# Two layers of differential attention, convolution, pooling and gated feed-forward

A Trainium2 kernel in raw Bass, and a series of changes to it. Each change is traced through the code, then its result is given.

The kernel streams weight pieces through a ring of `RING` = 4 slots: the sync engine loads `raw`, the scalar engine rounds it into `whi`, the vector engine puts the remainder into `wlo`, and the tensor engine multiplies both halves into eight PSUM banks. Each engine runs its own program for both layers, and hooks added with `at(idx, ...)` run when that engine reaches piece `idx`. The hooks carry attention for eight heads, a depthwise convolution, pooled windows, norms and the gated network. Semaphores that are never reset order the engines; most waits inside the layers are a per-layer base such as `l * NH` plus a count. After the last layer the result is scaled per token in `xt` and stored to `outT`.

## The inputs

The reference program's inputs, by name, type and shape:

~~~text
x: float32 [1, 256, 2048]
norm_mix: float32 [2, 2048]
w_in: float32 [2, 2048, 4608]
lam_q1: float32 [2, 64]
lam_k1: float32 [2, 64]
lam_q2: float32 [2, 64]
lam_k2: float32 [2, 64]
diff_head_gain: float32 [2, 8, 128]
pool_w: float32 [2, 4, 128, 128]
pool_scale: float32 [2, 512]
conv_dw_w: float32 [2, 31, 512]
conv_dw_b: float32 [2, 512]
conv_ln_g: float32 [2, 512]
conv_ln_b: float32 [2, 512]
conv_pw_w: float32 [2, 512, 512]
conv_pw_b: float32 [2, 512]
w_out: float32 [2, 2048, 2048]
norm_ffn: float32 [2, 2048]
w_ffn_in: float32 [2, 2048, 11008]
ffn_conv_w: float32 [2, 3, 5504]
ffn_conv_b: float32 [2, 5504]
w_ffn_out: float32 [2, 5504, 2048]
final_norm: float32 [2048]
~~~

## The kernel

This version passes the check below. Parts that the changes do not touch are left out, as marked.

~~~python
import math
LAYERS = 2
DM = 2048
S = 256
P = 128
KC = DM // P
NH = 8
HALF = 64
CHUNK = 64
FF = 5504
FC = FF // P
POOL_WINDOWS = (2, 4, 8, 16)
CONV_K = 31
PAD = CONV_K - 1
NT = 4
RING = 4
PB = 8
PIECE = PB * P
A_COLS = (3584, 4096, 2048, 0, 1024, 512, 1536, 2560, 3072)
CV, CG, V0, Q0, K0, Q1, K1, V1, PO = range(9)
A_TILES = (4, 4, 2, 4, 4, 4, 4, 2, 4)
A_BANKS = ((0, 1, 2, 3), (5, 6, 7, 0), (4, 5), (1, 2, 3, 0), (4, 5, 6, 7), (1, 2, 3, 0), (1, 2, 3, 0), (2, 3), (0, 1, 2, 3))
B_CHUNKS = (0, 1, 12, 13, 2, 3, 14, 15, 8, 9, 10, 11, 4, 5, 6, 7)
CJ = FC // NT
CR = FC - CJ * NT
DP = (FC + 1) // 2
# ... lines 27 to 29 left out
CT = C0 + CJ * 16
D0 = CT + 12
PIECES = D0 + 4 * DP
assert PIECES % RING == 0
TA = [sum(A_TILES[:g]) for g in range(9)]
TB = sum(A_TILES)
TC = TB + 16
TT = TC + CJ * 8
TD = TT + 2 * NT
TILES = TD + 16
CREDIT = 8
DONE0, SLOT0 = 1, 1
LO0 = 1
P_NF, P_NN, P_HG, P_PS, P_DW = 0, 16, 32, 40, 44
P_DB = P_DW + 4 * CONV_K
P_LG, P_LB, P_PB = P_DB + 4, P_DB + 8, P_DB + 12
P_FF = P_DB + 16
P_LI = P_FF + 4 * FC
NPAR = P_LI + 2
P_LAM = NPAR
K_ND, K_ID, K_ON, K_IC = 0, 256, 384, 512
NCON = K_IC + 4 * 16
HEAD_SCALE = {g: tuple(2.0 ** (h + i + 1) for i in range(4)) for g, h in ((Q0, 0), (Q1, 4))}
SCORE_AT = (41, 44, 47, 50, 57, 60, 62, 65)
VALUES_AT = (47, 50, 53, 56, 64, 66, 68, 71)
LN_AT = 61
TAPS_AT = dict(zip(range(19, 60), (4, 4, 3, 4, 4, 3, 4, 4, 3, 4, 4, 3, 4, 3, 0, 2, 4, 4, 3, 4, 4, 3, 0, 3, 3, 2, 4, 3, 1, 3,
                                   0, 0, 2, 3, 0, 4, 4, 3, 0, 4, 6)))
assert sum(TAPS_AT.values()) == (CONV_K - 1) * NT
WARM = 9
COLS = NT * P
FRONT = 3 * COLS
FIRST_X = 4
X_PARTS = ((0, 2), (2, 2), (4, 2), (6, 2), (8, 4), (12, 4))
def group_ends():
    ends = [(g * 8 + 7, TA[g] + A_TILES[g] - 1) for g in range(9)]
    ends += [(B0 + 8 * g + 7, TB + 4 * g + 3) for g in range(4)]
    for j in range(CJ):
        ends += [(C0 + 16 * j + 7, TC + 8 * j + 3), (C0 + 16 * j + 15, TC + 8 * j + 7)]
    ends += [(CT + 5, TT + NT - 1), (CT + 11, TT + 2 * NT - 1)]
    ends += [(D0 + DP * g + DP - 1, TD + 4 * g + 3) for g in range(4)]
    return ends
ENDS = dict(group_ends())
SLOT_INCS = PIECES - len(ENDS)
def slot_count(idx):
    return idx + 1 - sum(1 for e in ENDS if e <= idx)
def lam_init(l):
    return 0.8 - 0.6 * math.exp(-0.3 * l)
STEPS = {"dve": 235, "loop": 5, "pool": 5}
SEEN = {}
def program(nc, xT, wstream, params, lamv, consts, poolw, pww, gain_rows, outT):
# ... lines 81 to 84 left out
    ALU, ACT, AX = mybir.AluOpType, mybir.ActivationFunctionType, mybir.AxisListType
    ctx = ExitStack()
    with ctx:
        def sb(name, shape, dt=f32, where=ctx):
            return where.enter_context(nc.sbuf_tensor(name, shape, dt))
        def sem(name):
            return ctx.enter_context(nc.semaphore(name))
# ... lines 92 to 119 left out
        with ExitStack() as mixers:
# ... lines 121 to 127 left out
            E = sb("E", [P, 2, 2, 3 * P], f32, mixers)
# ... lines 129 to 142 left out
        ps = [ctx.enter_context(nc.psum_tensor(f"bank{b}", [P, 512], f32)) for b in range(8)]
        S0, S1, AT = ps[4], ps[5], ps[6]
        OUT = AT[:, 0:S]
        MISC = ps[7][:, 0:S]
        PWISE = (ps[7][:, 0:S], ps[7][:, S:2 * S])
        POOLED = [ps[4][:, 0:S], ps[5][:, 0:S], MISC, ps[6][:, 0:S]]
        HEADS = POOLED
        lam_all = E[:, 0].rearrange("p m k -> p (m k)")
        lam_in, lam_prod = lam_all[:, 0:256], lam_all[:, 256:384]
        quarter_of = [y[:], gt[:, :, 0:S], qT[:, 0:4, :], kT[:, 0:4, :]]
        dist, ident, ones = con[:, K_ND:K_ND + S], con[:, K_ID:K_ID + P], con[:, K_ON:K_ON + P]
        raw_landed = [sem(f"raw_landed{s}") for s in range(RING)]
        hi_ready = sem("hi_ready")
        lo_ready = sem("lo_ready")
# ... lines 157 to 223 left out
        token_squared = sem("token_squared")
        token_summed, token_rms, token_rstd = sem("token_summed"), sem("token_rms"), sem("token_rstd")
        front_scaled = [sem(f"front_scaled{t}") for t in range(2)]
        back_scaled = sem("back_scaled")
        dve_step = sem("dve_step")
        pool_step = sem("pool_step")
        stored = [sem(f"stored{q}") for q in range(4)]
        HALVES = 28 + 2 * FC
        HC = 28
        DVE_STEPS, DVE_LOOP = STEPS["dve"], STEPS["loop"]
        POOL_STEPS = STEPS["pool"]
        FFG = CJ + 1
        class Steps:
            def __init__(self, eng, s):
                self.eng, self.sem, self.base, self.n = eng, s, 0, 0
            def rebase(self, base):
                self.base, self.n = base, 0
            def step(self, ins):
                ins.then_inc(self.sem, 1)
                self.n += 1
            def settle(self, back=0):
                self.eng.wait_ge(self.sem, self.base + self.n - back)
        block = ctx.enter_context(nc.Block())
        @block.sync
        def _(sp):
            sp.dma_start(par[:, P_NN:P_NN + KC], params[LAYERS][:, 0:KC]).then_inc(gain_loaded, 16)
            sp.dma_start(raw[:, 0, 0:PIECE // 2], wstream[0, :, 0:PIECE // 2]).then_inc(half_landed, 16)
            sp.dma_start(raw[:, 0, PIECE // 2:], wstream[0, :, PIECE // 2:]).then_inc(raw_landed[0], 16)
            def load_x(part):
                c, n = X_PARTS[part]
                sp.dma_start(x[:, c:c + n, :], xT[:, c:c + n, :]).then_inc(x_loaded[part], 16)
            for s in range(1, RING):
                load_x(s)
                sp.dma_start(raw[:, s, :], wstream[s, :, :]).then_inc(raw_landed[s], 16)
            for part in (4, 5):
                load_x(part)
            def load(r, s):
                sp.wait_ge(lo_ready, r * RING + (s - RING + 1) + LO0)
                sp.dma_start(raw[:, s, :], wstream[bass.ds(r * RING + s, 1), :, :]
                             .rearrange("o p c -> p (o c)")).then_inc(raw_landed[s], 16)
            with sp.Fori(1, LAYERS * PIECES // RING) as r:
                for s in range(RING):
                    load(r, s)
            for s in range(2):
                load(LAYERS * PIECES // RING, s)
            for t in range(2):
                sp.wait_ge(front_scaled[t], 1)
                sp.dma_start(outT[:, t, 0:FRONT], xt[:, t, 0:FRONT]).then_inc(stored[t], 16)
            for t in range(2):
                sp.wait_ge(back_scaled, t + 1)
                sp.dma_start(outT[:, t, FRONT:DM], xt[:, t, FRONT:DM]).then_inc(stored[2 + t], 16)
            for q in range(4):
                sp.wait_ge(stored[q], 16)
        @block.scalar
        def _(act):
            def gain_hi(c, gains):
                nc.scalar.activation(xg[:, c, 0:S], x[:, c, :], ACT.Copy,
                                     scale=par[:, gains + c:gains + c + 1]).then_inc(xhi_ready, 1)
            def high_half(s, a, b, done):
                nc.scalar.activation(whi[:, s, a:b], raw[:, s, a:b], ACT.Copy).then_inc(done, 1)
            act.dma_start(x[:, 0:2, :], xT[:, 0:2, :]).then_inc(x_loaded[0], 16)
            act.wait_ge(evacuated, CREDIT)
            nc.scalar.activation(credit[:, 0:1], eps[:, 0:1], ACT.Copy)
            act.wait_ge(gain_loaded, 16)
            act.wait_ge(x_loaded[0], 16)
            gain_hi(0, P_NN)
            act.wait_ge(half_landed, 16)
            high_half(0, 0, PIECE // 2, half_hi)
            gain_hi(1, P_NN)
            act.wait_ge(raw_landed[0], 16)
            high_half(0, PIECE // 2, PIECE, hi_ready)
            act.wait_ge(raw_landed[1], 16)
            high_half(1, 0, PIECE, hi_ready)
            act.wait_ge(x_loaded[1], 16)
            gain_hi(2, P_NN)
            gain_hi(3, P_NN)
            act.dma_start(con[:], consts).then_inc(consts_loaded, 16)
            for l in range(LAYERS):
                hidden = hidden_of[l]
                def hi(idx, rel, count=None):
                    s = rel % RING
                    act.wait_ge(raw_landed[s], (l * (PIECES // RING) + (idx - s) // RING + 1) * 16
                                if isinstance(idx, int) else count[2])
                    if isinstance(idx, int):
# ... lines 308 to 316 left out
                    else:
                        act.wait_ge(slot_free, count[1])
                    nc.scalar.activation(whi[:, s, :], raw[:, s, :], ACT.Copy).then_inc(hi_ready, 1)
                def halves(tile, banks, scales=(1.0,) * NT):
                    for i, b in enumerate(banks):
                        act.wait_ge(acc_done, l * TILES + tile + i + 1 + DONE0)
                        nc.scalar.activation(half[:, i, :], ps[b][:, S:2 * S], ACT.Copy,
                                             scale=scales[i]).then_inc(half_ready, 1)
                def halves_a(g):
                    before = {CV: None, CG: TA[CG], Q0: None, K0: TA[K0], Q1: TA[Q1], K1: TA[K1], PO: TA[K1] + 4}[g]
# ... lines 327 to 331 left out
                def residual_hi(g, tile, gains):
                    for i in range(NT):
                        c = 4 * g + i
                        act.wait_ge(evacuated, l * TILES + tile + i + 1 + CREDIT)
                        gain_hi(c, gains)
                def rms(n):
                    act.wait_ge(stat_done, l * 2 + n + 1)
                    w = S + 2 if n == 0 else S
                    nc.scalar.activation(rstd[:, 0:w], ps[4][:, 0:w], ACT.Sqrt, bias=eps[:, 0:1],
                                         scale=1.0 / DM).then_inc(rms_ready, 1)
                def square_quarter(n, q):
                    if n:
                        act.wait_ge(evacuated, l * TILES + TB + 4 * q + 4 + CREDIT)
                    nc.scalar.activation(quarter_of[q], x[:, 4 * q:4 * q + 4, :], ACT.Square).then_inc(quarter_squared, 1)
                hooks = {}
                def at(idx, fn, *args):
                    hooks.setdefault(idx, []).append((fn, args))
                def run(a, b):
                    for idx in range(a, b):
                        hi(idx, idx)
                        for fn, args in hooks.get(idx, ()):
                            fn(*args)
                def load_params():
                    act.wait_ge(evacuated, l * TILES + CREDIT)
                    act.wait_ge(xg_ready, l * 32 + KC)
                    act.dma_start(par[:, 0:NPAR], params[bass.ds(l, 1)].rearrange("o p n -> p (o n)")) \
                        .then_inc(params_loaded, 16)
                def load_lam():
                    act.dma_start(lam_in, lamv[bass.ds(l, 1)].partition_broadcast(P)).then_inc(lam_loaded, 16)
                def load_pointwise():
                    act.dma_start(pw_sb[:], pww[bass.ds(l, 1)].rearrange("o p c n -> p (o c) n")) \
                        .then_inc(pointwise_landed, 16)
                def load_poolw():
                    act.dma_start(poolw_sb[:], poolw[bass.ds(l, 1)].rearrange("o p c n -> p (o c) n")) \
                        .then_inc(poolw_landed, 16)
                def lam_exps():
                    act.wait_ge(params_loaded, (l + 1) * 16)
                    act.wait_ge(lam_dots, l + 1)
                    nc.scalar.activation(sm[:, 0, 0:2], mx[:, 0, 0:2], ACT.Exp).then_inc(lam_exp, 1)
                def sigmoid():
                    act.wait_ge(gate_scaled, l + 1)
                    nc.scalar.activation(half[:], half[:], ACT.Sigmoid).then_inc(gated, 1)
                def ln_square():
                    act.wait_ge(centred, l + 1)
                    nc.scalar.activation(y[:], gt[:, :, 0:S], ACT.Square).then_inc(squared, 1)
                def ln_std():
                    act.wait_ge(lnsq_done, l + 1)
                    nc.scalar.activation(y[:, 0, :], MISC, ACT.Sqrt, bias=eps[:, 1:2],
                                         scale=1.0 / (4 * P)).then_inc(lnstd_ready, 1)
                def swish():
                    act.wait_ge(normed, l + 1)
                    for i in range(4):
                        nc.scalar.activation(gt[:, i, 0:S], gt[:, i, 0:S], ACT.Silu, bias=par[:, P_LB + i:P_LB + i + 1],
                                             scale=par[:, P_LG + i:P_LG + i + 1]).then_inc(swish_ready, 1)
                def pw_hi(i):
                    act.wait_ge(pw_done, l * 2 + i // 2 + 1)
                    nc.scalar.activation(mix[:, 12 + i, 0:S], PWISE[i % 2], ACT.Identity,
                                         bias=par[:, P_PB + i:P_PB + i + 1]).then_inc(chi_ready, 1)
                def exps(h):
                    act.wait_ge(max_ready, 4 * (l * NH + h + 1))
                    for b in range(2):
                        for m in range(2):
                            e = E[:, h % 2, m, b * P:P + 2 * P * b]
                            nc.scalar.activation(e, e, ACT.Exp, bias=mx[:, h, 2 * b + m:2 * b + m + 1], scale=-1.0,
                                                 accum_out=sm[:, h, 2 * b + m:2 * b + m + 1]).then_inc(exp_ready, 1)
                def copy_attT(h):
                    act.wait_ge(attT_done, l * NH + h + 1)
                    if h:
                        act.wait_ge(head_done, l * NH + h)
                    nc.scalar.activation(attT[:], AT[:, 0:3 * P], ACT.Copy).then_inc(attT_ready, 1)
                def evac_v(g):
                    act.wait_ge(rstd_ready, l * 2 + 1)
                    hd = 0 if g == V0 else 4 * P
                    for t in range(2):
                        act.wait_ge(acc_done, l * TILES + TA[g] + t + 1 + DONE0)
                        nc.scalar.activation(v[:, t, hd:hd + 4 * P], ps[A_BANKS[g][t]][:], ACT.Copy,
                                             scale=rstd[:, S + t:S + t + 1]).then_inc(evacuated, 1)
                def first_taps():
                    act.wait_ge(params_loaded, (l + 1) * 16)
                    act.wait_ge(glu_ready, l + 1)
                    for i in range(NT):
                        nc.scalar.activation(gt[:, i, 0:S], glu[:, i, 0:S], ACT.Identity,
                                             bias=par[:, P_DB + i:P_DB + i + 1],
                                             scale=par[:, P_DW + i * CONV_K:P_DW + i * CONV_K + 1]).then_inc(first_tap, 1)
                def head_squares(h):
                    act.wait_ge(head_done, l * NH + h + 1)
                    nc.scalar.activation(qT[:, h, :], OUT, ACT.Copy).then_inc(head_copied, 1)
                    if h:
                        act.wait_ge(head_sq, l * 16 + 2 * h)
                    for b in range(2):
                        nc.scalar.activation(junk[:, b, :], OUT[:, b * P:b * P + P], ACT.Square, scale=rs[:, h, 2 * b:2 * b + 1],
                                             accum_out=hs[:, h, b:b + 1]).then_inc(head_sq, 1)
                def heads_rms(q):
                    act.wait_ge(head_sq, l * 16 + 8 * q + 8)
                    nc.scalar.activation(hr[:, 4 * q:4 * q + 4, :], hs[:, 4 * q:4 * q + 4, :], ACT.Sqrt,
                                         bias=eps[:, 0:1], scale=1.0 / P).then_inc(head_rms, 1)
                def head_hi(h, region):
                    act.wait_ge(headT_done, l * NH + h + 1)
                    nc.scalar.activation(mix[:, h, 0:S], region, ACT.Copy,
                                         scale=par[:, P_HG + h:P_HG + h + 1]).then_inc(hhi_ready, 1)
                def pool_hi(*tiles):
                    for i in tiles:
                        act.wait_ge(pool_done, l * 4 + i + 1)
                        nc.scalar.activation(mix[:, 8 + i, 0:S], POOLED[i], ACT.Copy,
                                             scale=par[:, P_PS + i:P_PS + i + 1]).then_inc(phi_ready, 1)
                def copy_turned(u):
                    g, t = divmod(u, 2)
                    act.wait_ge(x_turned, u + 1)
                    nc.scalar.activation(xt[:, t, g * COLS:g * COLS + COLS], ps[6 + t][:], ACT.Copy).then_inc(x_copied, 1)
                def load_gains():
                    act.dma_start(gains[:], gain_rows[0:1].partition_broadcast(P)).then_inc(gains_landed, 16)
# ... lines 443 to 454 left out
                def gate_taps(j, nt):
                    act.wait_ge(gate_ready, l * FFG + j + 1)
                    for i in range(nt):
                        col = P_FF + (j * NT + i) * 4
                        nc.scalar.activation(y[:, i, :], gt[:, i, 2:S + 2], ACT.Identity,
                                             bias=par[:, bass.ds(col + 3, 1)],
                                             scale=par[:, bass.ds(col + 2, 1)]).then_inc(tap_ready, 1)
                def gate_silu(j, nt):
                    act.wait_ge(taps_done, l * FC + j * NT + nt)
                    nc.scalar.activation(y[:, 0:nt, :], y[:, 0:nt, :], ACT.Silu).then_inc(silu_ready, 1)
                def up_halves(j, tile, nt):
                    act.wait_ge(evacuated, l * TILES + tile + CREDIT)
                    halves(tile, [4 + i for i in range(nt)])
                def hidden_hi(j, nt):
                    act.wait_ge(hid_ready, l * FFG + j + 1)
                    nc.scalar.activation(hidden[:, bass.ds(j * NT, nt), 0:S], half[:, 0:nt, :],
                                         ACT.Copy).then_inc(hidhi_ready, 1)
                for idx, load in ((6, load_params), (7, load_lam), (10, load_pointwise), (12, load_poolw)):
                    at(idx, load)
# ... lines 474 to 479 left out
                at(8 * V0 + 9, evac_v, V0)
                for h in range(NH):
                    n = SCORE_AT[h]
                    at(VALUES_AT[h] + 3, head_squares, h)
                    at(n + 4, exps, h)
                    at(n + 8, copy_attT, h)
                at(VALUES_AT[7] + 4, heads_rms, 1)
                at(18, sigmoid)
                at(LN_AT + 4, ln_square)
                at(70, heads_rms, 0)
                at(70, ln_std)
                at(70, swish)
                for h in range(4):
                    at(73 + 2 * (h // 2), head_hi, h, HEADS[h % 2])
                    at(79 + h // 2, head_hi, 4 + h, HEADS[h])
                for i in range(4):
                    at(73 + 3 * (i // 2), pw_hi, i)
                at(77, pool_hi, 0, 1)
                at(78, pool_hi, 2, 3)
                for g in range(9):
                    if g not in (V0, V1):
                        at(8 * g + 9, halves_a, g)
                for g in range(4):
                    at(B0 + 8 * g + 11, residual_hi, g, TB + 4 * g, P_NF)
# ... lines 504 to 534 left out
                run(4, 5)
                act.wait_ge(x_loaded[5], 16)
                act.wait_ge(evacuated, l * TILES + CREDIT)
                for c in range(12, KC):
# ... lines 539 to 552 left out
                run(CT + 5, PIECES + 2)
            nc.scalar.activation(credit[:, 0:1], eps[:, 0:1], ACT.Sqrt)
            token_squares(3)
            act.wait_ge(token_summed, 1)
            nc.scalar.activation(rt[:], rt[:], ACT.Sqrt, bias=eps[:, 0:1], scale=1.0 / DM).then_inc(token_rms, 1)
            act.wait_ge(token_rstd, 1)
            nc.scalar.activation(xt[:, 0, 0:FRONT], xt[:, 0, 0:FRONT], ACT.Copy, scale=rt[:, 0:1]).then_inc(front_scaled[0], 1)
        @block.vector
        def _(dve):
            st = Steps(dve, dve_step)
            step, settle = st.step, st.settle
            step(nc.vector.memset(eps[:, 0:1], 1e-6))
            step(nc.vector.memset(eps[:, 1:2], 1e-5))
# ... lines 566 to 569 left out
            def gain_lo(c, gains, count):
                dve.wait_ge(xhi_ready, count)
                nc.vector.scalar_tensor_tensor(out=xg[:, c, S:2 * S], in0=x[:, c, :],
                                               scalar=par[:, gains + c:gains + c + 1], in1=xg[:, c, 0:S],
                                               op0=ALU.mult, op1=ALU.subtract).then_inc(xg_ready, 1)
            def low_half(s, a, b, done, count):
                dve.wait_ge(done, count)
                nc.vector.tensor_tensor(wlo[:, s, a:b], raw[:, s, a:b], whi[:, s, a:b], ALU.subtract).then_inc(lo_ready, 1)
            dve.wait_ge(gain_loaded, 16)
            gain_lo(0, P_NN, 1)
            low_half(0, 0, PIECE // 2, half_hi, 1)
            gain_lo(1, P_NN, 2)
            low_half(0, PIECE // 2, PIECE, hi_ready, 1)
            low_half(1, 0, PIECE, hi_ready, 2)
            gain_lo(2, P_NN, 3)
            gain_lo(3, P_NN, 4)
            START = st.n
            for l in range(LAYERS):
                hidden = hidden_of[l]
                st.rebase(l * DVE_STEPS + START)
                def lo(idx, rel):
                    s = rel % RING
                    dve.wait_ge(hi_ready, l * PIECES + idx + 1)
                    nc.vector.tensor_tensor(wlo[:, s, :], raw[:, s, :], whi[:, s, :], ALU.subtract).then_inc(lo_ready, 1)
                def add_halves(tile, banks, dst, h0, scales=None):
                    for i, b in enumerate(banks):
                        dve.wait_ge(half_ready, l * HALVES + h0 + i + 1)
# ... lines 597 to 599 left out
                        else:
                            ins = nc.vector.tensor_tensor(dst[i], ps[b][:, 0:S], half[:, i, :], ALU.add)
                        ins.then_inc(evacuated, 1 if i < len(banks) - 1 else NT - i)
                    dve.wait_ge(evacuated, l * TILES + tile + NT + CREDIT)
                def rbc(nt):
                    return rstd[:, None, 0:S].to_broadcast([P, nt, S])
# ... lines 606 to 614 left out
                def scale_conv_values():
                    step(nc.vector.tensor_tensor(glu[:, :, PAD:], glu[:, :, PAD:], rbc(NT), ALU.mult))
                def add_quarter(n, q):
                    dve.wait_ge(quarter_squared, l * 8 + 4 * n + q + 1)
                    if q > 1:
                        dve.wait_ge(quarters_added, l * 8 + 4 * n + q - 1)
                    nc.vector.tensor_tensor(y[:], y[:], quarter_of[q], ALU.add).then_inc(quarters_added, 1)
                def fold_quarters(n):
                    dve.wait_ge(quarters_added, l * 8 + 4 * n + 3)
                    nc.vector.tensor_tensor(y[:, 0:2, :], y[:, 0:2, :], y[:, 2:4, :], ALU.add).then_inc(quarters_added, 1)
                    dve.wait_ge(quarters_added, l * 8 + 4 * n + 4)
                    nc.vector.tensor_tensor(ssq[:], y[:, 0, :], y[:, 1, :], ALU.add).then_inc(ssq_ready, 1)
                def make_glu():
                    dve.wait_ge(gated, l + 1)
                    settle()
                    nc.vector.tensor_tensor(glu[:, :, PAD:], glu[:, :, PAD:], half[:], ALU.mult).then_inc(glu_ready, 1)
# ... lines 631 to 645 left out
                def ln_centre():
                    dve.wait_ge(lnsum_done, l + 1)
                    nc.vector.scalar_tensor_tensor(out=gt[:, :, 0:S], in0=MISC[:, None, :].to_broadcast([P, NT, S]),
                                                   scalar=-1.0 / (4 * P), in1=gt[:, :, 0:S],
                                                   op0=ALU.mult, op1=ALU.add).then_inc(centred, 1)
                def ln_scale():
                    dve.wait_ge(lnstd_ready, l + 1)
                    step(nc.vector.reciprocal(y[:, 1, :], y[:, 0, :]))
                    settle()
                    nc.vector.tensor_tensor(gt[:, :, 0:S], gt[:, :, 0:S], y[:, 1:2, :].to_broadcast([P, NT, S]),
                                            ALU.mult).then_inc(normed, 1)
                def pw_lo(i):
                    dve.wait_ge(chi_ready, l * 4 + i // 2 * 2 + 2)
                    nc.vector.scalar_tensor_tensor(out=mix[:, 12 + i, S:2 * S], in0=PWISE[i % 2],
                                                   scalar=par[:, P_PB + i:P_PB + i + 1], in1=mix[:, 12 + i, 0:S],
                                                   op0=ALU.add, op1=ALU.subtract).then_inc(mixc_ready, 1)
                def evac_qk(g):
                    t, h = (qT, kT)[g in (K0, K1)], (0 if g in (Q0, K0) else 4)
                    add_halves(TA[g], A_BANKS[g], [t[:, h + i, :] for i in range(NT)], H0[g],
                               HEAD_SCALE[g] if g in HEAD_SCALE else None)
                    scale = HALF ** -0.5 if t is qT else -1.0
                    nc.vector.scalar_tensor_tensor(out=t[:, h:h + 4, :], in0=t[:, h:h + 4, :], scalar=scale,
                                                   in1=rbc(NT), op0=ALU.mult, op1=ALU.mult).then_inc(qkv_ready, 1)
                def evac_v(g):
                    hd = 0 if g == V0 else 4 * P
                    for t in range(2):
                        dve.wait_ge(acc_done, l * TILES + TA[g] + t + 1 + DONE0)
                        nc.vector.tensor_scalar(v[:, t, hd:hd + 4 * P], ps[A_BANKS[g][t]][:], rstd[:, S + t:S + t + 1], None,
                                                ALU.mult).then_inc(evacuated, 1)
                def maxes(h):
                    if h == 0:
# ... lines 677 to 686 left out
                def inverse_sums(h):
# ... lines 688 to 691 left out
                    step(nc.vector.scalar_tensor_tensor(out=ratio[:, h, :], in0=sums[:, :, 0],
                                                        scalar=par[:, P_LAM:P_LAM + 1], in1=inverses[:, :, 1],
                                                        op0=ALU.mult, op1=ALU.mult))
                def combine(h):
                    settle()
                    if h > 1:
                        dve.wait_ge(attT_done, l * NH + h - 1)
                    for b in range(2):
                        sl = slice(b * P, P + 2 * P * b)
                        nc.vector.scalar_tensor_tensor(out=att[:, h % 2, sl], in0=E[:, h % 2, 1, sl],
                                                       scalar=ratio[:, h, b:b + 1], in1=E[:, h % 2, 0, sl],
                                                       op0=ALU.mult, op1=ALU.add).then_inc(att_ready, 1)
                def scale_heads(q):
                    dve.wait_ge(head_rms, l * 2 + q + 1)
# ... lines 706 to 708 left out
                    for h in range(4 * q, 4 * q + 4):
                        for b in range(2):
                            o = qT[:, h, b * P:b * P + P]
                            nc.vector.tensor_scalar(o, o, hr[:, h, b:b + 1], rs[:, h, 2 * b:2 * b + 1],
                                                    ALU.mult, ALU.mult).then_inc(head_scaled, 1)
                def head_lo(h, region):
                    dve.wait_ge(hhi_ready, l * NH + h + 1)
                    nc.vector.scalar_tensor_tensor(out=mix[:, h, S:2 * S], in0=region,
                                                   scalar=par[:, P_HG + h:P_HG + h + 1], in1=mix[:, h, 0:S],
                                                   op0=ALU.mult, op1=ALU.subtract).then_inc(mixh_ready, 1)
                def evac_pool():
                    add_halves(TA[PO], A_BANKS[PO], [glu[:, i, PAD:] for i in range(NT)], H0[PO])
                    nc.vector.tensor_tensor(glu[:, :, PAD:], glu[:, :, PAD:], rbc(NT), ALU.mult).then_inc(pool_in, 1)
                    dve.wait_ge(pool_in, l + 1)
                W = PAD + S
# ... lines 724 to 731 left out
                def pooled(*pairs):
                    if pairs[0][0] == 2:
                        dve.wait_ge(windowed, l + 1)
                    for i, src in pairs:
                        step(nc.vector.tensor_tensor(half[:, i, 0:16], src[:, PAD:PAD + 16],
                                                     con[:, K_IC + 16 * i:K_IC + 16 * i + 16], ALU.mult))
                        nc.vector.scalar_tensor_tensor(out=half[:, i, 16:S], in0=src[:, PAD + 16:W],
                                                       scalar=1.0 / POOL_WINDOWS[i], in1=glu[:, i, PAD + 16:W],
                                                       op0=ALU.mult, op1=ALU.subtract).then_inc(pooled_ready, 1)
                    settle()
                    i = pairs[0][0]
# ... lines 743 to 768 left out
                def inverse_rms(n):
                    dve.wait_ge(rms_ready, l * 2 + n + 1)
                    w = S + 2 if n == 0 else S
                    nc.vector.reciprocal(rstd[:, 0:w], rstd[:, 0:w]).then_inc(rstd_ready, 1)
                    dve.wait_ge(rstd_ready, l * 2 + n + 1)
# ... lines 774 to 780 left out
                def residual_lo(g, first, gains):
                    for c in range(4 * g, 4 * g + NT):
                        gain_lo(c, gains, l * 32 + KC + first + c + 1)
# ... lines 784 to 795 left out
                def gate_sums(j, tile, h0, nt):
                    add_halves(tile, range(nt), [gt[:, i, 2:] for i in range(nt)], h0)
                    nc.vector.tensor_tensor(gt[:, 0:nt, 2:], gt[:, 0:nt, 2:], rbc(nt), ALU.mult).then_inc(gate_ready, 1)
# ... lines 799 to 813 left out
                def up_sums(j, tile, h0, nt):
                    add_halves(tile, [4 + i for i in range(nt)], [half[:, i, :] for i in range(nt)], h0)
                    step(nc.vector.tensor_tensor(half[:, 0:nt, :], half[:, 0:nt, :], rbc(nt), ALU.mult))
# ... lines 817 to 821 left out
                def hidden_lo(j, nt):
                    dve.wait_ge(hidhi_ready, l * FFG + j + 1)
                    nc.vector.tensor_tensor(hidden[:, bass.ds(j * NT, nt), S:2 * S], half[:, 0:nt, :],
                                            hidden[:, bass.ds(j * NT, nt), 0:S], ALU.subtract).then_inc(hidden_ready, 1)
                def zero_front():
                    step(nc.vector.memset(gt[:, :, 0:2], 0.0))
                    settle()
                hooks = {}
                def at(idx, fn, *args):
                    hooks.setdefault(idx, []).append((fn, args))
# ... lines 832 to 843 left out
                at(12, lam_products)
                at(14, lam_and_gains)
                for h in range(NH):
                    n = SCORE_AT[h]
                    at(n + 3, maxes, h)
                    at(n + 5, inverse_sums, h)
                    at(n + 6, combine, h)
                at(71, scale_heads, 0)
                at(18, make_glu)
                at(8 * V1 + 9, evac_v, V1)
                at(LN_AT + 3, ln_centre)
                at(70, ln_scale)
                for h in range(4):
                    at(73 + 2 * (h // 2), head_lo, h, HEADS[h % 2])
                    at(79 + h // 2, head_lo, 4 + h, HEADS[h])
                for i in range(4):
                    at(73 + 3 * (i // 2), pw_lo, i)
                for g in (CV, CG):
                    at(8 * g + 9, evac_c, g)
                for g in (Q0, K0, Q1, K1):
# ... lines 864 to 925 left out
            dve.wait_ge(token_squared, 8)
            nc.vector.tensor_reduce(rt[:], ss[:], AX.X, ALU.add).then_inc(token_summed, 1)
            dve.wait_ge(token_rms, 1)
            nc.vector.reciprocal(rt[:], rt[:]).then_inc(token_rstd, 1)
            dve.wait_ge(token_rstd, 1)
            settle()
            nc.vector.tensor_scalar(xt[:, 1, 0:FRONT], xt[:, 1, 0:FRONT], rt[:, 1:2], None, ALU.mult).then_inc(front_scaled[1], 1)
            for t in range(2):
                nc.vector.scalar_tensor_tensor(out=xt[:, t, FRONT:DM], in0=xt[:, t, FRONT:DM], scalar=rt[:, t:t + 1],
                                               in1=gains[:, FRONT:DM], op0=ALU.mult, op1=ALU.mult).then_inc(back_scaled, 1)
        @block.gpsimd
        def _(pool):
            st = Steps(pool, pool_step)
            step, settle = st.step, st.settle
            pool.wait_ge(consts_loaded, 16)
            START = st.n
            for l in range(LAYERS):
                st.rebase(l * POOL_STEPS + START)
                pool.wait_ge(conv_done, l * NT + NT)
                step(nc.gpsimd.tensor_tensor(sq[:], gt[:, 0:2, 0:S], gt[:, 2:4, 0:S], ALU.add))
                settle()
                nc.gpsimd.tensor_tensor(sq[:, 0, :], sq[:, 0, :], sq[:, 1, :], ALU.add).then_inc(presummed, 1)
                pool.wait_ge(presummed, l * 2 + 1)
                pool.wait_ge(squared, l + 1)
                step(nc.gpsimd.tensor_tensor(sq[:], y[:, 0:2, :], y[:, 2:4, :], ALU.add))
                settle()
                nc.gpsimd.tensor_tensor(sq[:, 0, :], sq[:, 0, :], sq[:, 1, :], ALU.add).then_inc(presummed, 1)
                pool.wait_ge(pool_in, l + 1)
                W = PAD + S
                step(nc.gpsimd.tensor_tensor(win0[:, :, 1:W], glu[:, 2:4, 1:W], glu[:, 2:4, 0:W - 1], ALU.add))
                settle()
                step(nc.gpsimd.tensor_tensor(win1[:, :, 3:W], win0[:, :, 3:W], win0[:, :, 1:W - 2], ALU.add))
                settle()
                step(nc.gpsimd.tensor_tensor(win0[:, :, 7:W], win1[:, :, 7:W], win1[:, :, 3:W - 4], ALU.add))
                settle()
                nc.gpsimd.tensor_tensor(win1[:, 1, 15:W], win0[:, 1, 15:W], win0[:, 1, 7:W - 8],
                                        ALU.add).then_inc(windowed, 1)
                SEEN["pool"] = st.n
        @block.tensor
        def _(pe):
# ... lines 966 to 968 left out
            for l in range(LAYERS):
                hidden = hidden_of[l]
                def high_product(bank, s, blk, mov, first):
                    nc.tensor.matmul(ps[bank][:], whi[:, s, blk * P:blk * P + P], mov, start=first, stop=False)
                def low_product(bank, s, blk, mov, last):
                    return nc.tensor.matmul(ps[bank][:, 0:S], wlo[:, s, blk * P:blk * P + P], mov[:, 0:S],
                                            start=False, stop=last)
                hooks = {}
                def at(idx, fn, *args):
                    hooks.setdefault(idx, []).append((fn, args))
                def arrived(idx, j=None):
                    pe.wait_ge(lo_ready, l * PIECES + idx + 1 + LO0)
# ... lines 981 to 1045 left out
                def mm(out, lhsT, rhs, first=True, last=True):
                    return nc.tensor.matmul(out, lhsT, rhs, start=first, stop=last)
# ... lines 1048 to 1056 left out
                def ln_sum():
                    pe.wait_ge(presummed, l * 2 + 1)
                    mm(MISC, ones, sq[:, 0, :]).then_inc(lnsum_done, 1)
                def ln_sq():
                    pe.wait_ge(presummed, l * 2 + 2)
                    mm(MISC, ones, sq[:, 0, :]).then_inc(lnsq_done, 1)
                def pointwise(pair):
# ... lines 1064 to 1068 left out
                    for d in (2 * pair, 2 * pair + 1):
                        for c in range(4):
                            last = mm(PWISE[d % 2], pw_sb[:, c, d * P:d * P + P], gt[:, c, 0:S], c == 0, c == 3)
                    last.then_inc(pw_done, 1)
                def scores(h):
                    pe.wait_ge(qkv_ready, l * 4 + (2 if h < 4 else 4))
                    if h == 0:
                        pe.wait_ge(rstd_ready, l * 2 + 1)
                    else:
                        pe.wait_ge(max_ready, 4 * (l * NH + h))
                    for b in range(2):
                        for m, bank in enumerate((S0, S1)):
                            rows = slice(HALF * m, HALF * m + HALF)
                            last = mm(bank[:, b * P:P + 2 * P * b], qT[rows, h, b * P:b * P + P],
                                      kT[rows, h, 0:P * (b + 1)])
                    last.then_inc(scores_done, 1)
                def transpose_att(h):
                    pe.wait_ge(att_ready, l * 16 + 2 * h + 2)
                    if h:
                        pe.wait_ge(head_sq, l * 16 + 2 * h)
                    for n in range(3):
                        last = nc.tensor.transpose(AT[:, n * P:n * P + P], att[:, h % 2, n * P:n * P + P], ident)
                    last.then_inc(attT_done, 1)
                def values(h):
                    pe.wait_ge(attT_ready, l * NH + h + 1)
                    if h in (0, 4):
                        pe.wait_ge(evacuated, l * TILES + TA[V0 if h == 0 else V1] + 2 + CREDIT)
                    hd = slice(h * P, h * P + P)
                    mm(OUT[:, 0:P], attT[:, 0:P], v[:, 0, hd])
                    mm(OUT[:, P:S], attT[:, P:2 * P], v[:, 0, hd], True, False)
                    mm(OUT[:, P:S], attT[:, 2 * P:3 * P], v[:, 1, hd], False, True).then_inc(head_done, 1)
                def transpose_head(h, region):
                    pe.wait_ge(head_scaled, l * 16 + 2 * h + 2)
                    if h < 2:
                        pe.wait_ge(max_ready, 4 * (l * NH + NH))
                    elif h < 4:
                        pe.wait_ge(mixh_ready, l * NH + h - 1)
                    else:
                        pe.wait_ge(mixp_ready, l * 4 + h - 3)
                    for b in range(2):
                        last = nc.tensor.transpose(region[:, b * P:b * P + P], qT[:, h, b * P:b * P + P], ident)
                    last.then_inc(headT_done, 1)
                def pool_products(*tiles):
                    pe.wait_ge(poolw_landed, (l + 1) * 16)
                    for i in tiles:
                        pe.wait_ge(pooled_ready, l * 6 + (3 if i < 2 else 6))
                        if i == 0:
                            pe.wait_ge(mixh_ready, l * NH + 4)
                        elif i == 2:
                            pe.wait_ge(mixc_ready, l * 4 + 4)
                        elif i == 3:
                            pe.wait_ge(head_sq, l * 16 + 16)
                        mm(POOLED[i], poolw_sb[:, i, :], half[:, i, :]).then_inc(pool_done, 1)
                at(8, stats, 0)
# ... lines 1123 to 1128 left out
                    at(SCORE_AT[h], scores, h)
                for pair in range(2):
                    at(70 + 2 * pair, pointwise, pair)
                at(74, pool_products, 0, 1)
                at(75, pool_products, 2, 3)
                for h in range(4):
                    at(70 + h // 2, transpose_head, h, HEADS[h % 2])
                    at(76 + h // 2, transpose_head, 4 + h, HEADS[h])
                at(C0 + 6, stats, 1)
                def x_moving(k):
                    return xg[:, k, :]
                def x_from(n):
                    return lambda k: pe.wait_ge(xg_ready, l * 32 + 16 * n + k + 1)
# ... lines 1142 to 1152 left out
                def mix_ready(k):
# ... lines 1154 to 1156 left out
                    elif c < 8:
                        pe.wait_ge(mixh_ready, l * NH + c + 1)
                    else:
                        pe.wait_ge(mixp_ready, l * 4 + c - 8 + 1)
# ... lines 1161 to 1258 left out
    def col(v):
        return v.reshape(-1, P).T
# ... lines 1261 to 1288 left out
def kernel(**inputs):
# ... lines 1290 to 1295 left out
    aps = [nc.dram_tensor(n, v.shape, mybir.dt.from_np(v.dtype), kind="ExternalInput").ap() for n, v in arrays.items()]
    outT = nc.dram_tensor("outT", (P, 2, DM), mybir.dt.float32, kind="ExternalOutput").ap()
# ... lines 1298 to 1301 left out
~~~

## The check

Each version is built for the chip and then run in the instruction-level simulator with its race detector on. The run must end, and the outputs must be finite and agree with the reference within bounds. A version can fail by a data race (a PSUM bank conflict among them), a semaphore race, a deadlock, NaN or inf, wrong values, a read of memory that it has not written, or a refusal by the build. The simulator fills memory that was never written with NaN and refuses most reads of bytes that still belong to an earlier tile.

## Change 1, to the kernel above

~~~diff
--- before.py
+++ after.py
@@ -292,11 +292,11 @@
             gain_hi(1, P_NN)
             act.wait_ge(raw_landed[0], 16)
             high_half(0, PIECE // 2, PIECE, hi_ready)
-            act.wait_ge(raw_landed[1], 16)
-            high_half(1, 0, PIECE, hi_ready)
             act.wait_ge(x_loaded[1], 16)
             gain_hi(2, P_NN)
             gain_hi(3, P_NN)
+            act.wait_ge(raw_landed[1], 16)
+            high_half(1, 0, PIECE, hi_ready)
             act.dma_start(con[:], consts).then_inc(consts_loaded, 16)
             for l in range(LAYERS):
                 hidden = hidden_of[l]
@@ -483,7 +483,6 @@
                     at(VALUES_AT[h] + 3, head_squares, h)
                     at(n + 4, exps, h)
                     at(n + 8, copy_attT, h)
-                at(VALUES_AT[7] + 4, heads_rms, 1)
                 at(18, sigmoid)
                 at(LN_AT + 4, ln_square)
                 at(70, heads_rms, 0)
~~~

The change moves the scalar engine's `high_half(1, 0, PIECE, hi_ready)` behind `gain_hi(2)` and `gain_hi(3)`, and deletes the hook that runs `heads_rms(1)`. Two things are to be checked: whether the waits on `hi_ready` and `xhi_ready` in the vector prologue can all be met in the new order, and whether `hr` and `head_rms` are still produced for every call of `scale_heads`.

The scalar prologue now issues `gain_hi(2, P_NN)`, `gain_hi(3, P_NN)`, then `high_half(1, 0, PIECE, hi_ready)`. Their waits, on `x_loaded[1]` and `raw_landed[1]`, are for DMAs that the sync engine issues without waiting. The vector engine takes `hi_ready` 2, then `xhi_ready` 3 and 4; the scalar engine supplies all three without needing the vector engine in between. This place holds.

In layer 0 the only remaining hook, `at(70, heads_rms, 0)`, brings `head_rms` to 1. `scale_heads(0)` then brings `head_scaled` to 8, two for each of four heads. On the tensor engine `transpose_head` for head 4, at index 76, awaits `l * 16 + 2 * h + 2` = 10. Only `scale_heads` with q = 1 can add that, and it awaits `head_rms` 2.

The next increment of `head_rms` is layer 1's `heads_rms(0)`. The scalar engine cannot reach it: at index 79 `head_hi` for head 4 awaits `headT_done` 5, which that same transpose must add. Scalar waits for tensor, tensor for vector, vector for scalar: a deadlock.

Verdict: it deadlocks.

Result: the version deadlocked.

~~~text
DeadlockException: Deadlock detected!
simulate(): machine quiescent with 10 timeline(s) still parked — deadlock:
  Core 0: ACT waits for PE, PE waits for DVE, DVE waits for ACT.
  The program has branches, so an instruction said to be still to come may never run.
  Core 0: ACT is stuck at I-621 (Activation, kernel.py:430): headT_done (Sem164) is 4 and must be >= 5. PE I-7164 (Matmult, kernel.py:1108) would add 1, but comes 2 instructions after I-7162, where PE is stuck; 11 more instructions would add to it.
  Core 0: PE is stuck at I-7162 (EventSemaphore, just before kernel.py:1108): head_scaled (Sem163) is 8 and must be >= 10. DVE I-3363 (TensorScalarPtr, kernel.py:711) would add 1, but comes 2 instructions after I-3360, where DVE is stuck; 23 more instructions would add to it.
[cut]
~~~

## Change 2, to the kernel above

This one passes the check and is taken as given; a later change starts from it.

~~~diff
--- before.py
+++ after.py
@@ -56,9 +56,10 @@
 TAPS_AT = dict(zip(range(19, 60), (4, 4, 3, 4, 4, 3, 4, 4, 3, 4, 4, 3, 4, 3, 0, 2, 4, 4, 3, 4, 4, 3, 0, 3, 3, 2, 4, 3, 1, 3,
                                    0, 0, 2, 3, 0, 4, 4, 3, 0, 4, 6)))
 assert sum(TAPS_AT.values()) == (CONV_K - 1) * NT
-WARM = 9
+WARM = 6
 COLS = NT * P
 FRONT = 3 * COLS
+STORES = ((1, 0), (0, 0), (1, 1), (1, 2), (0, 1), (0, 2), (1, 3), (0, 3))
 FIRST_X = 4
 X_PARTS = ((0, 2), (2, 2), (4, 2), (6, 2), (8, 4), (12, 4))
 def group_ends():
@@ -227,7 +228,7 @@
         back_scaled = sem("back_scaled")
         dve_step = sem("dve_step")
         pool_step = sem("pool_step")
-        stored = [sem(f"stored{q}") for q in range(4)]
+        stored = [sem(f"stored{q}") for q in range(len(STORES))]
         HALVES = 28 + 2 * FC
         HC = 28
         DVE_STEPS, DVE_LOOP = STEPS["dve"], STEPS["loop"]
@@ -246,14 +247,14 @@
         block = ctx.enter_context(nc.Block())
         @block.sync
         def _(sp):
-            sp.dma_start(par[:, P_NN:P_NN + KC], params[LAYERS][:, 0:KC]).then_inc(gain_loaded, 16)
             sp.dma_start(raw[:, 0, 0:PIECE // 2], wstream[0, :, 0:PIECE // 2]).then_inc(half_landed, 16)
             sp.dma_start(raw[:, 0, PIECE // 2:], wstream[0, :, PIECE // 2:]).then_inc(raw_landed[0], 16)
             def load_x(part):
                 c, n = X_PARTS[part]
                 sp.dma_start(x[:, c:c + n, :], xT[:, c:c + n, :]).then_inc(x_loaded[part], 16)
             for s in range(1, RING):
-                load_x(s)
+                if s > 1:
+                    load_x(s)
                 sp.dma_start(raw[:, s, :], wstream[s, :, :]).then_inc(raw_landed[s], 16)
             for part in (4, 5):
                 load_x(part)
@@ -266,13 +267,13 @@
                     load(r, s)
             for s in range(2):
                 load(LAYERS * PIECES // RING, s)
-            for t in range(2):
-                sp.wait_ge(front_scaled[t], 1)
-                sp.dma_start(outT[:, t, 0:FRONT], xt[:, t, 0:FRONT]).then_inc(stored[t], 16)
-            for t in range(2):
-                sp.wait_ge(back_scaled, t + 1)
-                sp.dma_start(outT[:, t, FRONT:DM], xt[:, t, FRONT:DM]).then_inc(stored[2 + t], 16)
-            for q in range(4):
+            for q, (t, c) in enumerate(STORES):
+                if c < 3:
+                    sp.wait_ge(front_scaled[t], c + 1)
+                else:
+                    sp.wait_ge(back_scaled, 2 - t)
+                sp.dma_start(outT[:, t, c * COLS:c * COLS + COLS], xt[:, t, c * COLS:c * COLS + COLS]).then_inc(stored[q], 16)
+            for q in range(len(STORES)):
                 sp.wait_ge(stored[q], 16)
         @block.scalar
         def _(act):
@@ -282,6 +283,8 @@
             def high_half(s, a, b, done):
                 nc.scalar.activation(whi[:, s, a:b], raw[:, s, a:b], ACT.Copy).then_inc(done, 1)
             act.dma_start(x[:, 0:2, :], xT[:, 0:2, :]).then_inc(x_loaded[0], 16)
+            act.dma_start(par[:, P_NN:P_NN + KC], params[LAYERS][:, 0:KC]).then_inc(gain_loaded, 16)
+            act.dma_start(x[:, 2:4, :], xT[:, 2:4, :]).then_inc(x_loaded[1], 16)
             act.wait_ge(evacuated, CREDIT)
             nc.scalar.activation(credit[:, 0:1], eps[:, 0:1], ACT.Copy)
             act.wait_ge(gain_loaded, 16)
@@ -292,11 +295,11 @@
             gain_hi(1, P_NN)
             act.wait_ge(raw_landed[0], 16)
             high_half(0, PIECE // 2, PIECE, hi_ready)
-            act.wait_ge(raw_landed[1], 16)
-            high_half(1, 0, PIECE, hi_ready)
             act.wait_ge(x_loaded[1], 16)
             gain_hi(2, P_NN)
             gain_hi(3, P_NN)
+            act.wait_ge(raw_landed[1], 16)
+            high_half(1, 0, PIECE, hi_ready)
             act.dma_start(con[:], consts).then_inc(consts_loaded, 16)
             for l in range(LAYERS):
                 hidden = hidden_of[l]
@@ -483,7 +486,6 @@
                     at(VALUES_AT[h] + 3, head_squares, h)
                     at(n + 4, exps, h)
                     at(n + 8, copy_attT, h)
-                at(VALUES_AT[7] + 4, heads_rms, 1)
                 at(18, sigmoid)
                 at(LN_AT + 4, ln_square)
                 at(70, heads_rms, 0)
@@ -494,6 +496,7 @@
                     at(79 + h // 2, head_hi, 4 + h, HEADS[h])
                 for i in range(4):
                     at(73 + 3 * (i // 2), pw_hi, i)
+                at(VALUES_AT[7] + 4, heads_rms, 1)
                 at(77, pool_hi, 0, 1)
                 at(78, pool_hi, 2, 3)
                 for g in range(9):
@@ -556,7 +559,9 @@
             act.wait_ge(token_summed, 1)
             nc.scalar.activation(rt[:], rt[:], ACT.Sqrt, bias=eps[:, 0:1], scale=1.0 / DM).then_inc(token_rms, 1)
             act.wait_ge(token_rstd, 1)
-            nc.scalar.activation(xt[:, 0, 0:FRONT], xt[:, 0, 0:FRONT], ACT.Copy, scale=rt[:, 0:1]).then_inc(front_scaled[0], 1)
+            for c in range(3):
+                o = xt[:, 0, c * COLS:c * COLS + COLS]
+                nc.scalar.activation(o, o, ACT.Copy, scale=rt[:, 0:1]).then_inc(front_scaled[0], 1)
         @block.vector
         def _(dve):
             st = Steps(dve, dve_step)
@@ -580,9 +585,9 @@
             low_half(0, 0, PIECE // 2, half_hi, 1)
             gain_lo(1, P_NN, 2)
             low_half(0, PIECE // 2, PIECE, hi_ready, 1)
-            low_half(1, 0, PIECE, hi_ready, 2)
             gain_lo(2, P_NN, 3)
             gain_lo(3, P_NN, 4)
+            low_half(1, 0, PIECE, hi_ready, 2)
             START = st.n
             for l in range(LAYERS):
                 hidden = hidden_of[l]
@@ -847,7 +852,7 @@
                     n = SCORE_AT[h]
                     at(n + 3, maxes, h)
                     at(n + 5, inverse_sums, h)
-                    at(n + 6, combine, h)
+                    at(n + 5, combine, h)
                 at(71, scale_heads, 0)
                 at(18, make_glu)
                 at(8 * V1 + 9, evac_v, V1)
@@ -929,8 +934,10 @@
             nc.vector.reciprocal(rt[:], rt[:]).then_inc(token_rstd, 1)
             dve.wait_ge(token_rstd, 1)
             settle()
-            nc.vector.tensor_scalar(xt[:, 1, 0:FRONT], xt[:, 1, 0:FRONT], rt[:, 1:2], None, ALU.mult).then_inc(front_scaled[1], 1)
-            for t in range(2):
+            for c in range(3):
+                o = xt[:, 1, c * COLS:c * COLS + COLS]
+                nc.vector.tensor_scalar(o, o, rt[:, 1:2], None, ALU.mult).then_inc(front_scaled[1], 1)
+            for t in (1, 0):
                 nc.vector.scalar_tensor_tensor(out=xt[:, t, FRONT:DM], in0=xt[:, t, FRONT:DM], scalar=rt[:, t:t + 1],
                                                in1=gains[:, FRONT:DM], op0=ALU.mult, op1=ALU.mult).then_inc(back_scaled, 1)
         @block.gpsimd
~~~

## Change 3, on top of change 2

~~~diff
--- before.py
+++ after.py
@@ -148,6 +148,8 @@
         PWISE = (ps[7][:, 0:S], ps[7][:, S:2 * S])
         POOLED = [ps[4][:, 0:S], ps[5][:, 0:S], MISC, ps[6][:, 0:S]]
         HEADS = POOLED
+        PAIRS = (S0[:, 0:S], S0[:, S:2 * S])
+        MAPS = [AT] * (NH - 1) + [S1]
         lam_all = E[:, 0].rearrange("p m k -> p (m k)")
         lam_in, lam_prod = lam_all[:, 0:256], lam_all[:, 256:384]
         quarter_of = [y[:], gt[:, :, 0:S], qT[:, 0:4, :], kT[:, 0:4, :]]
@@ -401,7 +403,7 @@
                     act.wait_ge(attT_done, l * NH + h + 1)
                     if h:
                         act.wait_ge(head_done, l * NH + h)
-                    nc.scalar.activation(attT[:], AT[:, 0:3 * P], ACT.Copy).then_inc(attT_ready, 1)
+                    nc.scalar.activation(attT[:], MAPS[h][:, 0:3 * P], ACT.Copy).then_inc(attT_ready, 1)
                 def evac_v(g):
                     act.wait_ge(rstd_ready, l * 2 + 1)
                     hd = 0 if g == V0 else 4 * P
@@ -429,7 +431,7 @@
                     nc.scalar.activation(hr[:, 4 * q:4 * q + 4, :], hs[:, 4 * q:4 * q + 4, :], ACT.Sqrt,
                                          bias=eps[:, 0:1], scale=1.0 / P).then_inc(head_rms, 1)
                 def head_hi(h, region):
-                    act.wait_ge(headT_done, l * NH + h + 1)
+                    act.wait_ge(headT_done, l * NH + (h // 2 * 2 + 2 if h < 4 else h + 1))
                     nc.scalar.activation(mix[:, h, 0:S], region, ACT.Copy,
                                          scale=par[:, P_HG + h:P_HG + h + 1]).then_inc(hhi_ready, 1)
                 def pool_hi(*tiles):
@@ -492,7 +494,7 @@
                 at(70, ln_std)
                 at(70, swish)
                 for h in range(4):
-                    at(73 + 2 * (h // 2), head_hi, h, HEADS[h % 2])
+                    at(73 + h // 2, head_hi, h, PAIRS[h % 2])
                     at(79 + h // 2, head_hi, 4 + h, HEADS[h])
                 for i in range(4):
                     at(73 + 3 * (i // 2), pw_hi, i)
@@ -717,7 +719,7 @@
                             nc.vector.tensor_scalar(o, o, hr[:, h, b:b + 1], rs[:, h, 2 * b:2 * b + 1],
                                                     ALU.mult, ALU.mult).then_inc(head_scaled, 1)
                 def head_lo(h, region):
-                    dve.wait_ge(hhi_ready, l * NH + h + 1)
+                    dve.wait_ge(hhi_ready, l * NH + (h // 2 * 2 + 2 if h < 4 else h + 1))
                     nc.vector.scalar_tensor_tensor(out=mix[:, h, S:2 * S], in0=region,
                                                    scalar=par[:, P_HG + h:P_HG + h + 1], in1=mix[:, h, 0:S],
                                                    op0=ALU.mult, op1=ALU.subtract).then_inc(mixh_ready, 1)
@@ -859,7 +861,7 @@
                 at(LN_AT + 3, ln_centre)
                 at(70, ln_scale)
                 for h in range(4):
-                    at(73 + 2 * (h // 2), head_lo, h, HEADS[h % 2])
+                    at(73 + h // 2, head_lo, h, PAIRS[h % 2])
                     at(79 + h // 2, head_lo, 4 + h, HEADS[h])
                 for i in range(4):
                     at(73 + 3 * (i // 2), pw_lo, i)
@@ -1091,13 +1093,17 @@
                     last.then_inc(scores_done, 1)
                 def transpose_att(h):
                     pe.wait_ge(att_ready, l * 16 + 2 * h + 2)
-                    if h:
+                    if h == NH - 1:
+                        pe.wait_ge(max_ready, 4 * (l * NH + NH))
+                    elif h:
                         pe.wait_ge(head_sq, l * 16 + 2 * h)
                     for n in range(3):
-                        last = nc.tensor.transpose(AT[:, n * P:n * P + P], att[:, h % 2, n * P:n * P + P], ident)
+                        last = nc.tensor.transpose(MAPS[h][:, n * P:n * P + P], att[:, h % 2, n * P:n * P + P], ident)
                     last.then_inc(attT_done, 1)
                 def values(h):
                     pe.wait_ge(attT_ready, l * NH + h + 1)
+                    if h == NH - 1:
+                        pe.wait_ge(head_sq, l * 16 + 2 * h)
                     if h in (0, 4):
                         pe.wait_ge(evacuated, l * TILES + TA[V0 if h == 0 else V1] + 2 + CREDIT)
                     hd = slice(h * P, h * P + P)
@@ -1109,7 +1115,7 @@
                     if h < 2:
                         pe.wait_ge(max_ready, 4 * (l * NH + NH))
                     elif h < 4:
-                        pe.wait_ge(mixh_ready, l * NH + h - 1)
+                        pe.wait_ge(mixh_ready, l * NH + 2)
                     else:
                         pe.wait_ge(mixp_ready, l * 4 + h - 3)
                     for b in range(2):
@@ -1139,7 +1145,7 @@
                 at(74, pool_products, 0, 1)
                 at(75, pool_products, 2, 3)
                 for h in range(4):
-                    at(70 + h // 2, transpose_head, h, HEADS[h % 2])
+                    at(70 + h // 2, transpose_head, h, PAIRS[h % 2])
                     at(76 + h // 2, transpose_head, 4 + h, HEADS[h])
                 at(C0 + 6, stats, 1)
                 def x_moving(k):
~~~

The change transposes heads 0 to 3 into the two halves of `S0`, waiting by pairs, and puts the last head's transposed attention map in `S1`. Two things are to be checked: whether tensor, scalar and vector accesses to bank 4 through `PAIRS` never overlap, and whether `S1` and `OUT` are free when `transpose_att` and `values` write them for head 7.

`PAIRS` is the two halves of bank 4. Heads 0 and 1 are transposed there after `max_ready` `4 * (l * NH + NH)`, the count `exps(7)` awaits. Both `head_hi` wait for `headT_done` `l * NH + 2`, after both transposes; both `head_lo` wait for `hhi_ready` `l * NH + 2`, after both scalar reads; heads 2 and 3 wait for `mixh_ready` `l * NH + 2`, after both vector reads. Their own counts are 4 and 4, and pool product 0 enters bank 4 after `mixh_ready` `l * NH + 4`. Every handover covers the pair, so one engine holds the bank at a time.

`S1` last held scores, and `transpose_att(7)` waits for the same `max_ready`. `copy_attT(7)` reads it at scalar index 73, ahead of `head_hi(3)` at 74, so pool product 1 in bank 5, behind the `mixh_ready` 4 wait, comes after that read.

`values(7)` writes `OUT` after `head_sq` `l * 16 + 14`, two squares for each of heads 0 to 6. Its `attT_ready` count 8 also covers `copy_attT(6)`, the last read of an attention map in `AT`. Both banks are free.

Verdict: it passes the check.

Result: the version passed the check.

## Change 4, on top of change 3

~~~diff
--- before.py
+++ after.py
@@ -431,7 +431,7 @@
                     nc.scalar.activation(hr[:, 4 * q:4 * q + 4, :], hs[:, 4 * q:4 * q + 4, :], ACT.Sqrt,
                                          bias=eps[:, 0:1], scale=1.0 / P).then_inc(head_rms, 1)
                 def head_hi(h, region):
-                    act.wait_ge(headT_done, l * NH + (h // 2 * 2 + 2 if h < 4 else h + 1))
+                    act.wait_ge(headT_done, l * NH + h + 1)
                     nc.scalar.activation(mix[:, h, 0:S], region, ACT.Copy,
                                          scale=par[:, P_HG + h:P_HG + h + 1]).then_inc(hhi_ready, 1)
                 def pool_hi(*tiles):
~~~

The change makes `head_hi(h)` wait on `headT_done` for its own head, where heads 0 to 3 had waited for both heads of their pair. Two things are to be checked: whether the tensor engine has finished writing bank 4 when `head_hi` reads `PAIRS[h % 2]`, and whether the pair wait on `hhi_ready` in `head_lo` still keeps vector reads apart from other accesses to that bank.

`transpose_head` for heads 0 and 1 stands at tensor index 70 and writes `PAIRS[0]` and `PAIRS[1]`, columns 0:256 and 256:512 of bank 4, on all 128 partitions. Head 0 brings `headT_done` to 1. Head 1 waits for `head_scaled` 4 and the same `max_ready` count as head 0, and for nothing that `head_hi(0)` adds, so nothing holds it behind that read.

`head_hi(0)` now waits for `headT_done` `l * NH + h + 1`, which is 1 in layer 0. It can read columns 0:256 while the tensor engine writes head 1 into columns 256:512 of the same bank. Its position at scalar index 73 does not by itself put it behind head 1's transposes. The Trainium skill's page "PSUM — Partial Sum Buffer" counts this as a collision even at disjoint columns. Heads 2 and 3 repeat it with count 3.

`head_lo(0)` and `head_lo(1)` wait for `hhi_ready` 2. That follows `head_hi(1)`, which needs `headT_done` 2, so both transposes and both scalar reads are over. Heads 2 and 3 are written after `mixh_ready` 2. The vector side holds; the scalar read against the tensor write does not.

Verdict: it fails with a data race.

Result: the version failed with a data race.

~~~text
PsumBankConflict: PSUM bank conflict (core 0): Activation READ(bank4) and the earlier PE WRITE(bank4) both use PSUM bank 4, partitions 0-31, and nothing orders them: the earlier instruction is PE instruction #1172 and engine Activation is only synchronized with PE instructions through #1170. Two engines may not access one 2048-byte PSUM bank within the same 32-partition quadrant at the same time, reads included and whether or not their bytes overlap (here partitions 0-127 on PE and 0-127 on Activation): the bank is one single-ported RAM per partition and the hardware does not arbitrate. On trn2 the NEFF runs to completion and NRT reports TRAINIUM_NC_ERROR_TYPE_PSUM_COLLISION (NRT_EXEC_COMPLETED_WITH_ERR, code 1004), a colliding read can return corrupted data and a colliding Activation or DVE write is mostly dropped; measured for every pairing of a PE write, an Activation read or write and a DVE read or write in one block, clean across quadrants and across banks. Order the two with a semaphore wait, or put them on different banks. (neuron-cc's scheduler fences such pairs, in a pass concourse does not run; Tile serializes the accesses to each PSUM bank.)
[cut]
~~~
